# A change to a kernel

A Trainium2 kernel in raw Bass. Each change is traced through the code before it is run; then its result is given, and at the end why.

## The inputs

From the reference program:

~~~python
D_MODEL = 1024
BATCH = 1
SEQ = 512
DEPTH = 1
DEC_BATCH = 1
DEC_SEQ = 64
PAST_LEN = 512
CHUNK = 64
WINDOW = 128
WIN_CHUNKS = WINDOW // CHUNK
ATTN_HEADS = 8
ATTN_KV_HEADS = 2
ATTN_GROUP = ATTN_HEADS // ATTN_KV_HEADS
ATTN_HEAD_DIM = 64
RET_HEADS = 4
RET_KEY_DIM = 128
RET_VALUE_DIM = 256
RET_ROPE_BASE = 10000.0
FFN_HIDDEN = ((8 * D_MODEL + 3 * 256 - 1) // (3 * 256)) * 256
PLE_DIM = 256
NORM_EPS = 1e-6
GN_EPS = 1e-5
IN_SIZES = (ATTN_HEADS * ATTN_HEAD_DIM, ATTN_KV_HEADS * ATTN_HEAD_DIM, ATTN_KV_HEADS * ATTN_HEAD_DIM,
            RET_HEADS * RET_KEY_DIM, RET_HEADS * RET_KEY_DIM, RET_HEADS * RET_VALUE_DIM,
            RET_HEADS * RET_VALUE_DIM, D_MODEL, D_MODEL)
D_IN = sum(IN_SIZES)
kernel_name = 'swa_sink_retention_hybrid_stream_step'
_drawn_inputs = setup_inputs
def setup_inputs(seed: int = 0) -> dict:
    key = jax.random.key(seed)
    ks = jax.random.split(key, 24)
    f32 = jnp.float32
    n_win = min(WINDOW, PAST_LEN)
    def nrm(k, shape, scale):
        return jax.random.normal(k, shape, f32) * scale
    def gain(k):
        return 1.0 + nrm(k, (DEPTH, D_MODEL), 0.01)
    return {
        'x_prompt': nrm(ks[0], (BATCH, SEQ, D_MODEL), 1.0),
        'x_sample': nrm(ks[1], (DEC_BATCH, DEC_SEQ, D_MODEL), 1.0),
        'p_prompt': nrm(ks[2], (DEPTH, BATCH, SEQ, PLE_DIM), 1.0),
        'p_sample': nrm(ks[3], (DEPTH, DEC_BATCH, DEC_SEQ, PLE_DIM), 1.0),
        'cache_attn_k': nrm(ks[4], (DEPTH, DEC_BATCH, n_win, ATTN_KV_HEADS, ATTN_HEAD_DIM), 1.0),
        'cache_attn_v': nrm(ks[5], (DEPTH, DEC_BATCH, n_win, ATTN_KV_HEADS, ATTN_HEAD_DIM), 1.0),
        'state_ret': nrm(ks[6], (DEPTH, DEC_BATCH, RET_HEADS, RET_KEY_DIM, RET_VALUE_DIM), 0.5),
        'g_mix_pre': gain(ks[7]),
        'w_in': nrm(ks[8], (DEPTH, D_MODEL, D_IN), D_MODEL ** -0.5),
        'attn_sinks': nrm(ks[9], (DEPTH, ATTN_HEADS), 1.0),
        'w_branch_attn': nrm(ks[10], (DEPTH, ATTN_HEADS * ATTN_HEAD_DIM, D_MODEL), (ATTN_HEADS * ATTN_HEAD_DIM) ** -0.5),
        'w_branch_ret': nrm(ks[11], (DEPTH, RET_HEADS * RET_VALUE_DIM, D_MODEL), (RET_HEADS * RET_VALUE_DIM) ** -0.5),
        'w_out': nrm(ks[12], (DEPTH, D_MODEL, D_MODEL), D_MODEL ** -0.5),
        'g_mix_post': gain(ks[13]),
        'g_ffn_pre': gain(ks[14]),
        'w_ffn_gate': nrm(ks[15], (DEPTH, D_MODEL, FFN_HIDDEN), D_MODEL ** -0.5),
        'w_ffn_up': nrm(ks[16], (DEPTH, D_MODEL, FFN_HIDDEN), D_MODEL ** -0.5),
        'w_ffn_down': nrm(ks[17], (DEPTH, FFN_HIDDEN, D_MODEL), FFN_HIDDEN ** -0.5),
        'g_ffn_post': gain(ks[18]),
        'w_ple_proj': nrm(ks[19], (DEPTH, PLE_DIM, D_MODEL), PLE_DIM ** -0.5),
        'w_ple_gate': nrm(ks[20], (DEPTH, D_MODEL, D_MODEL), D_MODEL ** -0.5),
    }
def setup_inputs(seed=0):
    import zlib
    import numpy as np
    out = dict(_drawn_inputs(seed))
    spreads = {}
    factors = {'g_mix_pre': 3.462,
     'attn_sinks': 8.0,
     'g_mix_post': 6.909,
     'g_ffn_pre': 7.156,
     'g_ffn_post': 8.0}
    for name, (base, spread) in spreads.items():
        noise = np.random.default_rng([zlib.crc32(name.encode()), seed]).standard_normal(out[name].shape)
        drawn = base * np.exp(spread * noise) if base else spread * noise
        out[name] = __import__('jax').numpy.asarray(drawn.astype(out[name].dtype))
    for name, factor in factors.items():
        out[name] = (out[name] * factor).astype(out[name].dtype)
    return out
~~~

## The kernel

This version passes the check below. Parts that the changes do not touch are left out, as marked.

~~~python
from contextlib import ExitStack
import numpy as np
import concourse.bass as bass
from concourse import mybir
F32 = mybir.dt.float32
F32R = mybir.dt.float32r
ALU = mybir.AluOpType
ACT = mybir.ActivationFunctionType
P = 128
D = 1024
SEQ, DEC = 512, 64
ROWS = SEQ + DEC
# ... lines 13 to 15 left out
KD = D // P
HEADS, KV, HD = 8, 2, 64
GROUP = HEADS // KV
# ... lines 19 to 21 left out
FFN = 2816
FT = FFN // P
# ... lines 24 to 43 left out
U_OUT, J_OUT = U_MRG2 + 8, J_MRG2 + 8
# ... lines 45 to 114 left out
PLAIN = 3
QUART = KD // 2 * P
HT, HP = 3, HALF // 3
PRODUCTS = 7
# ... lines 119 to 121 left out
PA0, PS1, PS2, PA1, PS4, PS3, PB1 = range(PRODUCTS)
# ... lines 123 to 126 left out
def event_order():
# ... lines 128 to 135 left out
        order += [("prod", i, t) for i in tiles if i >= PLAIN for t in range(PRODUCTS)]
# ... lines 137 to 139 left out
    return order + split("gate", range(4)) + both("gate", range(4, KD))
def use_order():
    order = [("out", c) for c in range(KD)] + [("ffn", n) for n in range(2 * PLAIN)]
    for g, tiles in enumerate(GROUPS):
        order += [("prod", i, t) for i in tiles if i >= PLAIN for t in range(PRODUCTS)]
        order += [("down", KD * g + c) for c in range(KD)]
    return order + [("gate", c) for c in range(KD)]
EVENTS = event_order()
EVENT = {e: n + 1 for n, e in enumerate(EVENTS)}
def last_event(u):
    return EVENT[u] if u[0] == "prod" else EVENT[u + (1,)]
def weight_places():
    quarter, made, freed = {}, {}, {}
# ... lines 153 to 161 stand in the diff
        q += size
    return quarter, made, freed
QUARTER, MADE, FREED = weight_places()
def raw_places():
    place, count, freed = {}, {}, {}
    used = [U_OUT - 1, U_OUT, 0, 0]
# ... lines 168 to 174 stand in the diff
        place[u], count[u], freed[u] = s, 32 * loads[s], used[s]
        used[s] = MADE[("prod", u[1], PRODUCTS - 1)] if u[0] == "prod" else MADE[u]
        r += 1
    return place, count, freed
RAW, LOADS, RAW_FREED = raw_places()
def bank_turns():
# ... lines 181 to 183 left out
    for e in EVENTS:
        if e[0] == "prod":
# ... lines 186 to 207 left out
def encoder_layer(nc, x_p, x_s, p_p, p_s, cache_k, cache_v, state_in, g_mix_pre, w_in, sinks_in,
                  w_ba, w_br, w_out, g_mix_post, g_ffn_pre, w_fg, w_fu, w_fd, g_ffn_post, w_pp, w_pg,
                  table_in, scratch, y_p, y_s, k_p, v_p, r_p, k_s, v_s, r_s):
    with ExitStack() as ctx:
        base = (nc.sbuf_base + 63) // 64 * 64
        cursor = [base]
        def place(name, shape, dt=F32, at=None):
            size = int(np.prod(shape[1:])) * 4
            if at is None:
                at = cursor[0]
                cursor[0] += (size + 31) // 32 * 32
            assert at + size <= nc.sbuf_usable_end, (name, at + size, nc.sbuf_usable_end)
            return nc.alloc_sbuf_tensor_at(name, shape, dt, offset=at)
        def sem(name):
            return ctx.enter_context(nc.semaphore(name))
        tab = place("tab", [P, T_COLS])
        rot = place("rot", [P, 2, ROWS])
        ident = tab[:, T_ID:T_ID + P]
# ... lines 226 to 233 stand in the diff
        zt = place("zt", [P, 2, ROWS])
        ta = place("ta", [P, ROWS])
        tb = place("tb", [P, ROWS])
        ph_at = cursor[0]
# ... lines 238 to 260 left out
        cursor[0] = f_at
# ... lines 262 to 297 left out
        yh = place("yh", [P, KD, ROWS], F32R, at=c_at)
        ml = place("ml", [P, KD, ROWS], F32R, at=e_at)
        yl = place("yl", [P, KD, ROWS], F32R, at=d_at)
# ... lines 301 to 305 left out
        fl_at = fh_at + f_tiles * ROWS * 4
        fh = place("fh", [P, f_tiles, ROWS], F32R, at=fh_at)
        fl = place("fl", [P, f_tiles, ROWS], F32R, at=fl_at)
# ... lines 309 to 316 stand in the diff
        whi_p = place("whi_p", [P, KP, D], F32R)
        wlo_p = place("wlo_p", [P, KP, D], F32R)
        cursor[0] = fh_at
        yt = place("yt", [P, 2, HALF])
        y_row = place("y_row", [P, 4, HT, P])
# ... lines 322 to 327 stand in the diff
        cursor[0] = base + P * 4
        sqacc = place("sqacc", [P, ROWS])
        sq_out = place("sq_out", [P, 2, HALF])
        sq_at = cursor[0]
        sq_res = place("sq_res", [P, 3, HALF])
        assert cursor[0] <= base + (T_COLS + 2 * ROWS) * 4
        kept = place("kept", [P, 4, HALF], at=kept_at)
# ... lines 335 to 347 left out
        cache_in = sem("cache_in")
        loaded = [sem(f"loaded{s}") for s in range(4)]
# ... lines 350 to 355 stand in the diff
        init_done = sem("init_done")
        gain_t, gain_ready, sinks_ready = sem("gain_t"), sem("gain_ready"), sem("sinks_ready")
# ... lines 358 to 378 left out
        sq_ready, sq_added, sqr_ready, sqr_added = sem("sq_ready"), sem("sq_added"), sem("sqr_ready"), sem("sqr_added")
# ... lines 380 to 386 left out
        gate_ready, u3_ready, f_ready, f_hi, f_lo = (
            sem("gate_ready"), sem("u3_ready"), sem("f_ready"), sem("f_hi"), sem("f_lo"))
# ... lines 389 to 403 left out
        wpg_v = w_pg[0].rearrange("(k p) n -> p k n", p=P)
# ... lines 405 to 412 left out
        def raw_of(s):
            return raw[:, s, :] if s < 2 else raw2[:, s - 2, :]
        def hi_of(q):
# ... lines 416 to 421 stand in the diff
            return ap.rearrange("p (h n) -> p h n", h=2)
        block = ctx.enter_context(nc.Block())
        @block.sync
        def _(sp):
            def load(vs, parts):
                v, s = vs
                wait(sp, lo_ready, 2 * v + s - 1)
                assert len(parts) == 2
                for dst, src in parts:
                    sp.dma_start(dst, src).then_inc(loaded[s], 16)
# ... lines 432 to 444 left out
            def x_quarter(q):
# ... lines 446 to 448 left out
                sp.dma_start(x_row[0:DEC, RT - 1, cols], x_s[0][:, cols]).then_inc(x_in[q], 16)
# ... lines 450 to 473 left out
            def load_two(u, view, col, k0=0, ks=KD):
                s = RAW[u]
                if u in (("out", 2), ("out", 3)):
                    sp.wait_ge(unit_done, U_OUT)
                else:
                    sp.wait_ge(lo_ready, RAW_FREED[u])
                slot = raw_of(s).rearrange("p (k n) -> p k n", n=P)
                first = (ks + 1) // 2
                sp.dma_start(slot[:, 0:first, :], view[:, k0:k0 + first, col:col + P]).then_inc(loaded[s], 16)
                sp.dma_start(slot[:, first:ks, :], view[:, k0 + first:k0 + ks, col:col + P]).then_inc(loaded[s], 16)
            for c in range(4):
                load_two(("out", c), wo_v, P * c)
            sp.wait_ge(m_ready, KD)
            for k in range(KP):
                sp.dma_start(raw_p[:, k, :], wpp_v[:, k, :]).then_inc(ple_in, 16)
            for c in range(4, KD):
                load_two(("out", c), wo_v, P * c)
            for n in range(2 * PLAIN):
                load_two(("ffn", n), (wfg_v, wfu_v)[n % 2], P * (n // 2))
            for g, tiles in enumerate(GROUPS):
                for i in tiles:
                    if i >= PLAIN:
                        load_two(("prod", i, 0), wfg_v, P * i)
# ... lines 497 to 504 stand in the diff
                if h == 0:
                    sp.dma_start(y_p[0][0:HALF, at].rearrange("(i p) n -> p i n", p=HP), y_row[0:HP, q, :, :]
                                 ).then_inc(y_out[q], 16)
                else:
                    whole = HALF + 2 * HP
                    sp.dma_start(y_p[0][HALF:whole, at].rearrange("(i p) n -> p i n", p=HP), y_row[0:HP, q, 0:2, :]
                                 ).then_inc(y_out[q], 16)
                    sp.dma_start(y_p[0][whole:SEQ, at], y_row[0:SEQ - whole, q, 2, :]).then_inc(y_out[q], 16)
                    sp.dma_start(y_s[0][:, at], y_row[SEQ - whole:HP, q, 2, :]).then_inc(y_out[q], 16)
            for q in range(4):
                sp.wait_ge(y_out[q], Y_SENT[q])
        @block.tensor
        def _(pe):
# ... lines 518 to 527 left out
            def run_unit(vs, wa, rhs, ks=KD, k0=0, first=True, last=True, ready=None,
# ... lines 529 to 532 left out
                pe.wait_ge(lo_ready, 2 * v + s + 1)
# ... lines 534 to 549 left out
            def run_pair(units, jobs, rhs, ready, lag, before=None, tail=None):
                for step in range(KD + lag):
                    for n, k in ((0, step), (1, step - lag)):
# ... lines 553 to 559 left out
                        if k == 0:
                            wait(pe, acc_free[a], w)
                            pe.wait_ge(lo_ready, 2 * v + s + 1)
# ... lines 563 to 598 left out
            run_pair((unit(U_KV), unit(U_KV + 1)), (unit(J_KV), unit(J_KV + 1)), (xh, xl),
                     ready=lambda k: pe.wait_ge(xl_ready, k + 1), lag=3,
                     before=lambda k: x_transposes(k + 3) if 0 < k < KD - 3 else None, tail=first_factor)
# ... lines 602 to 731 left out
            seen = [0]
            def done(ins, e):
                seen[0] += 1
# ... lines 735 to 740 stand in the diff
                return hi[:, s % 2, at:at + P], lo[:, s % 2, at:at + P]
            def triple(e, weights, x_h, x_l, first, last):
                (w_h, w_l), bank = weights, bank_of(e)
# ... lines 744 to 746 left out
            def open_bank(e):
# ... lines 748 to 750 left out
                elif b == PB1:
# ... lines 752 to 757 left out
            def half_unit(kind, c, h, x_h, x_l, ks=KD, ready=None, hooks={}):
                e = (kind, c, h)
                pe.wait_ge(lo_ready, MADE[(kind, c)])
# ... lines 761 to 769 left out
            def several(kind, jobs, x_h, x_l, ks=KD, ready=None, hooks={}):
                for k in range(ks):
                    if ready is not None:
                        ready(k)
                    for c, h in jobs:
                        e = (kind, c, h)
                        if k == 0:
                            pe.wait_ge(lo_ready, MADE[(kind, c)])
                            open_bank(e)
                        ins = triple(e, weight((kind, c), k), x_h[:, k, cols(h)], x_l[:, k, cols(h)], k == 0, k == ks - 1)
                        if k == ks - 1:
                            done(ins, e)
                    if k in hooks:
                        hooks[k]()
            def half_sums_of(h, ready):
                pe.wait_ge(*ready)
                for i in range(HT):
                    at = h * HALF + i * HP
                    ins = nc.tensor.matmul(side[h][0:HP, HALF + i:HALF + i + 1], sqacc[:, at:at + HP], ones[:, 0:1],
                                           start=True, stop=True)
                ins.then_inc(half_sums[h], 1)
            def half_factor(h, n):
                pe.wait_ge(half_rstd[h], n + 1)
                for i in range(HT):
                    ins = nc.tensor.matmul(side[h][:, i * HP:(i + 1) * HP],
                                           rstd[0:HP, HT * h + i:HT * h + i + 1].to_broadcast([HP, P]),
                                           ident[0:HP, 0:HP], start=True, stop=True)
                ins.then_inc(half_bcast[h], 1)
            several("out", ((0, 0), (0, 1)), yh, ml, ready=lambda k: pe.wait_ge(m_lo, k + 1))
# ... lines 799 to 828 left out
            several("ffn", [(n, 0) for n in range(4)], yh, yl, ready=lambda k: pe.wait_ge(y_lo, k + 1))
            ple_units(range(PLE_FIRST, KD))
            several("ffn", ((0, 1), (1, 1)), yh, yl, ready=lambda k: pe.wait_ge(y_lo, KD + k + 1))
# ... lines 832 to 840 left out
            def product(i, t):
                e = ("prod", i, t)
                pe.wait_ge(lo_ready, MADE[e])
                if i == PLAIN and t in (PS1, PS2, PS3, PB1):
                    pe.wait_ge(t_lo, (PS1, PS2, PS3, PB1).index(t) + 1)
# ... lines 846 to 850 left out
            def f_wait(i):
                pe.wait_ge(f_lo, (3, 4, 6)[i] if i < PLAIN else PLAIN + i + 1)
            for g, tiles in enumerate(GROUPS):
# ... lines 854 to 858 left out
                several("down", ((c0, 0), (c0, 1)), fh, fl, ks, ready=lambda k: f_wait(tiles[k]))
                for c in range(c0 + 1, c0 + (KD if g < 2 else 4)):
                    for h in range(2):
                        half_unit("down", c, h, fh, fl, ks)
            for c in range(c0 + 4, c0 + KD):
                half_unit("down", c, 0, fh, fl, ks)
            half_unit("down", c0 + 4, 1, fh, fl, ks, hooks={4: lambda: half_sums_of(0, (sq_added, 24))})
            half_unit("down", c0 + 5, 1, fh, fl, ks, hooks={1: lambda: half_factor(0, 2)})
            half_unit("down", c0 + 6, 1, fh, fl, ks)
            half_unit("down", c0 + 7, 1, fh, fl, ks)
            def y_transposes(n):
                pe.wait_ge(y_ready, n + 1)
                wait(pe, y_rows, n - 1)
                for i in range(HT):
                    ins = nc.tensor.transpose(side[n % 2][0:HP, i * P:(i + 1) * P],
# ... lines 874 to 881 stand in the diff
                                                             5: lambda: y_transposes(3)})
            half_unit("gate", 4, 0, yh, yl, hooks={1: lambda: y_transposes(4), 4: lambda: y_transposes(5)})
            half_unit("gate", 4, 1, yh, yl, hooks={1: lambda: y_transposes(6), 3: lambda: y_transposes(7),
                                                   5: lambda: y_transposes(8)})
            for c in range(5, KD):
                for h in range(2):
                    half_unit("gate", c, h, yh, yl, hooks={4: lambda: y_transposes(2 * c + h - 1)})
# ... lines 889 to 891 left out
        def _(act):
            def split_hi(vs, n=KD * P):
                v, s = vs
                act.wait_ge(loaded[s], 32 * (v + 1))
                wait(act, unit_done, 2 * v + s - 1)
                nc.scalar.activation(whi[:, s, 0:n], raw[:, s, 0:n], ACT.Copy).then_inc(hi_ready, 1)
# ... lines 898 to 922 left out
            def row_factor(n):
                act.wait_ge(bcast_done, n + 1)
                nc.scalar.activation(rb[:, :], small[:, 0:ROWS], ACT.Copy).then_inc(rb_ready, 1)
# ... lines 926 to 928 left out
            for k in range(KP):
                act.wait_ge(xt_copied, KD + k + 1)
                nc.scalar.activation(ph[:, k, :], (ta, tb)[k][:, :], ACT.Copy).then_inc(ph_ready, 1)
# ... lines 932 to 934 left out
            nc.scalar.activation(va[0:DEC, RT, :], att[0:DEC, SEQ:SEQ + P], ACT.Copy).then_inc(va_rows, 1)
            nc.scalar.activation(k_row[:, 0, :], small[:, 1024:1152], ACT.Copy)
            nc.scalar.activation(k_row[0:DEC, 1, :], small[0:DEC, 1152:1280], ACT.Copy).then_inc(kv_rows, 1)
            split_hi(unit(U_HEAD))
            split_hi(unit(U_HEAD + 1))
            def att_piece(piece, g, b):
# ... lines 941 to 948 left out
                elif piece == "B":
                    if 0 in tiles:
                        act.wait_ge(att_t, n + 1)
                        nc.scalar.activation(prob_t[:, 0, 0:GROUP * nq], att[:, 0:GROUP * nq], ACT.Copy).then_inc(att_t0, 1)
                    else:
                        act.sem_inc(att_t0, 1)
                elif piece == "C":
# ... lines 956 to 958 left out
                    nc.scalar.activation(o_att[64 * g:64 * g + 64, :, span(P * b, nq)], src, ACT.Copy).then_inc(att_out, 1)
            def head_job(t, h):
                w, a = unit(J_HEAD + t, 6, h)
                if t in (0, 2):
# ... lines 963 to 967 left out
                    nc.scalar.activation(tb[64:128, :], zt[0:64, a, :], ACT.Copy).then_inc(swap_ready, 1)
# ... lines 969 to 1000 left out
            def gate(w, a, dst):
# ... lines 1002 to 1008 left out
            nc.scalar.activation(v_st[:, 0, :], cva[:, :], ACT.Copy).then_inc(cache_staged, 1)
            def branch_parts(tiles):
                for k in tiles:
                    dst, src = (ah[:, k, :], o_att[:, k, :]) if k < GROUP else \
                        (rh[:, k - GROUP, :], o_ret[:, k - GROUP, :])
                    nc.scalar.activation(dst, src, ACT.Copy).then_inc(branch_hi, 1)
# ... lines 1015 to 1036 left out
            def merged(c):
                act.wait_ge(m_ready, c + 1)
                settled()
                nc.scalar.activation(yh[:, span(c, 1), :].rearrange("p a n -> p (a n)"), ta[:, :], ACT.Copy).then_inc(m_hi, 1)
            with act.Fori(0, 4) as c:
                for n in range(4):
# ... lines 1043 to 1046 left out
                    if n >= 2:
                        w, a = unit(J_MRG + n, 4, c)
                        act.wait_ge(m_ready, c + 1)
                        gate(w, a, sig[:, span(c, 1), n - 2, :].rearrange("p a n -> p (a n)"))
            with act.Fori(0, 3) as c:
# ... lines 1052 to 1057 stand in the diff
                elif u in (("out", 2), ("out", 3)):
                    act.wait_ge(unit_done, U_OUT)
                elif FREED[u] > 0:
                    act.wait_ge(pe_done, FREED[u])
                q = QUARTER[u]
                dst = hi_of(q)
                if u[0] != "prod":
                    n = (down_tiles(u[1]) if u[0] == "down" else KD) * P
                    act.wait_ge(loaded[RAW[u]], LOADS[u])
                    nc.scalar.activation(dst[:, 0:n], raw_of(RAW[u])[:, 0:n], ACT.Copy).then_inc(hi_ready, 1)
                elif u[2] in (PA0, PA1, PB1):
                    part = ("prod", u[1], 1 if u[2] == PB1 else 0)
                    act.wait_ge(loaded[RAW[part]], LOADS[part])
                    at = 0 if u[2] == PA0 else QUART
                    nc.scalar.activation(dst[:, 0:QUART], raw_of(RAW[part])[:, at:at + QUART], ACT.Copy).then_inc(hi_ready, 1)
                else:
                    act.wait_ge(s_ready, 4 * (u[1] - PLAIN) + S_STEP[u[2]] + 1)
                    nc.scalar.activation(dst[:, 0:QUART], s_sum[:, S_STEP[u[2]], :], ACT.Copy).then_inc(hi_ready, 1)
# ... lines 1076 to 1080 left out
            def out_tile(c, h):
                e = ("out", c, h)
                act.wait_ge(pe_done, EVENT[e])
# ... lines 1084 to 1086 left out
                else:
                    n = SQUARES.index((c, h))
                    wait(act, sq_added, n - 1)
                    dst = sq_out[:, n % 2, :]
                nc.scalar.activation(dst, bank_of(e), ACT.Square).then_inc(bank_read[BANK[e]], 1)
            for c in range(4):
# ... lines 1093 to 1095 left out
                if c == 1:
                    act.wait_ge(ple_in, 32)
                    for k in range(KP):
                        nc.scalar.activation(whi_p[:, k, :], raw_p[:, k, :], ACT.Copy).then_inc(ple_hi, 1)
# ... lines 1100 to 1107 left out
            def y_high(k, h, src, n, ready):
                act.wait_ge(ready, n + 1)
                nc.scalar.activation(yh[:, k, cols(h)], src[:, k, cols(h)], ACT.Copy).then_inc(y_hi, 1)
            def ple_tile(c, h):
                e = ("ple", c, h)
                act.wait_ge(pe_done, EVENT[e])
                nc.scalar.activation(proj[:, c, cols(h)], bank_of(e), ACT.Copy).then_inc(bank_read[BANK[e]], 1)
# ... lines 1115 to 1144 left out
            def gate_silu(i, h):
                e = ("ffn", 2 * i, h)
                act.wait_ge(pe_done, EVENT[e])
                if i > 0:
                    before = ("ffn", 2 * i - 1, h)
                    act.wait_ge(bank_read[BANK[before]], TURN[before] + 1)
                nc.scalar.activation(tb[:, cols(h)], bank_of(e), ACT.Silu).then_inc(bank_read[BANK[e]], 1)
            def f_half(i, h):
                e = ("ffn", 2 * i + 1, h)
                act.wait_ge(bank_read[BANK[e]], TURN[e] + 1)
                nc.scalar.activation(fh[:, i, cols(h)], ta[:, cols(h)], ACT.Copy).then_inc(f_hi, 1)
            def t_high(t):
                act.wait_ge(t_ready, 4)
                nc.scalar.activation(th[:, t], t_full(t), ACT.Copy).then_inc(t_hi, 1)
# ... lines 1159 to 1186 left out
            def copy_out(e, dst):
                act.wait_ge(pe_done, EVENT[e])
                nc.scalar.activation(dst, bank_of(e), ACT.Copy).then_inc(bank_read[BANK[e]], 1)
            def f_high(i):
                act.wait_ge(f_ready, i - PLAIN + 1)
                nc.scalar.activation(fh[:, i - GROUPS[group_of(i)][0], :], ta[:, :], ACT.Copy).then_inc(f_hi, 1)
            def product_out(i, t, first, last):
# ... lines 1194 to 1202 left out
                if t == PS3:
                    for p in (PA1, PS4):
                        gate = ("prod", i, p)
                        act.wait_ge(bank_read[BANK[gate]], TURN[gate] + 1)
# ... lines 1207 to 1226 left out
            def down_square(c, h):
                e = ("down", 2 * KD + c, h)
# ... lines 1229 to 1231 left out
                else:
                    n = SQUARES.index((c, h))
                    act.wait_ge(sq_added, len(SQUARES) + max(n - 1, 0))
                    dst = sq_out[:, n % 2, :]
                nc.scalar.activation(dst, wd[:, c, cols(h)], ACT.Square).then_inc(sq_ready, 1)
            for c in range(4):
# ... lines 1238 to 1259 stand in the diff
                y_high(k, 1, res2, KD + k, res_done)
            def gate_out(n):
                e = Y_ORDER[n]
                act.wait_ge(pe_done, EVENT[e])
# ... lines 1264 to 1270 stand in the diff
                nc.scalar.activation(y_row[0:HP, n % 4, :, :].rearrange("p i n -> p (i n)"), side[n % 2][0:HP, 0:HT * P],
                                     ACT.Copy).then_inc(y_rows, 1)
            for n in range(4):
# ... lines 1274 to 1288 left out
        def _(dve):
            def settled():
                dve.sem_inc(dve_passed, 1)
            def split_lo(vs, n=KD * P):
                v, s = vs
                dve.wait_ge(hi_ready, 2 * v + s + 1)
                nc.vector.tensor_tensor(wlo[:, s, 0:n], raw[:, s, 0:n], whi[:, s, 0:n].bitcast(F32),
                                        ALU.subtract).then_inc(lo_ready, 1)
# ... lines 1297 to 1306 left out
            for k in range(KD + 1):
# ... lines 1308 to 1310 left out
                if k > 0:
                    dve.wait_ge(xt_copied, k)
                    dve.wait_ge(xh_ready, k)
                    nc.vector.scalar_tensor_tensor(xl[:, k - 1, :], x_t[:, k - 1, :], gains[:, k - 1:k],
                                                   xh[:, k - 1, :].bitcast(F32), ALU.mult, ALU.subtract).then_inc(xl_ready, 1)
# ... lines 1316 to 1344 left out
            for k in range(KP):
                dve.wait_ge(xt_copied, KD + k + 1)
                dve.wait_ge(ph_ready, k + 1)
                nc.vector.tensor_tensor(pl[:, k, :], (ta, tb)[k][:, :], ph[:, k, :].bitcast(F32),
                                        ALU.subtract).then_inc(pl_ready, 1)
# ... lines 1350 to 1400 left out
            def ret_piece(piece, c, r, slot):
# ... lines 1402 to 1426 left out
                elif piece == "N":
                    dve.wait_ge(ret_grstd, n + 1 + CREDIT)
                    dve.wait_ge(ret_C, n + 1 + CREDIT - earlier_use(c))
                    nc.vector.tensor_scalar(o_norm[:, c % 2, :], ret_o, moments[:, 0:1], grstd[:, 0:1],
                                            ALU.subtract, ALU.mult).then_inc(ret_norm, 1)
                elif piece == "C":
# ... lines 1433 to 1436 left out
                    gate = gr[:, span(slot, 1), :, at:at + size].rearrange("p a e n -> p (a e) n")
                    nc.vector.tensor_tensor(dst, src, gate, ALU.mult).then_inc(ret_gated, 1)
# ... lines 1439 to 1482 left out
            def branch_parts(tiles):
                for k in tiles:
                    dst, hi, src = (al[:, k, :], ah[:, k, :], o_att[:, k, :]) if k < GROUP else \
                        (rl[:, k - GROUP, :], rh[:, k - GROUP, :], o_ret[:, k - GROUP, :])
                    dve.wait_ge(branch_hi, k + 1)
                    nc.vector.tensor_tensor(dst, src, hi.bitcast(F32), ALU.subtract).then_inc(branch_lo, 1)
# ... lines 1489 to 1501 left out
            def gated(u, j, per, c, n, slot, col):
# ... lines 1503 to 1505 left out
                gate = sig[:, span(slot, 1), n, :].rearrange("p a (h n) -> p (a h) n", h=2)
                nc.vector.tensor_tensor(halves((tb, mb)[n][:, :]), acc_of(a), gate, ALU.mult).then_inc(acc_free[a], 1)
# ... lines 1508 to 1511 left out
            def merged_lo(c):
                dve.wait_ge(m_hi, c + 1)
                dst = ml[:, span(c, 1), :].rearrange("p a n -> p (a n)")
                hi = yh[:, span(c, 1), :].bitcast(F32).rearrange("p a n -> p (a n)")
                nc.vector.tensor_tensor(dst, ta[:, :], hi, ALU.subtract).then_inc(m_lo, 1)
# ... lines 1517 to 1539 left out
                w1, a1 = unit(J_MRG2 + 1, 2, c)
                merge_sum(c + 4, w1, a1)
                merged_lo(c + 4)
# ... lines 1543 to 1548 stand in the diff
                dst, high = lo_of(q), hi_of(q).bitcast(F32)
                if u[0] != "prod":
                    n = (down_tiles(u[1]) if u[0] == "down" else KD) * P
                    src = raw_of(RAW[u])
                else:
                    n = QUART
                    if u[2] in (PA0, PA1):
                        src = raw_of(RAW[("prod", u[1], 0)])[:, (0 if u[2] == PA0 else QUART):]
                    elif u[2] == PB1:
                        src = raw_of(RAW[("prod", u[1], 1)])[:, QUART:]
                    else:
                        src = s_sum[:, S_STEP[u[2]], :]
                nc.vector.tensor_tensor(dst[:, 0:n], src[:, 0:n], high[:, 0:n], ALU.subtract).then_inc(lo_ready, 1)
            for c in range(2, 4):
                lo(("out", c))
            def add_square(c, h):
# ... lines 1565 to 1567 left out
                wait(dve, sq_added, n)
                nc.vector.tensor_tensor(sqacc[:, cols(h)], sqacc[:, cols(h)], sq_out[:, n % 2, :], ALU.add).then_inc(sq_added, 1)
            for c in range(4):
# ... lines 1571 to 1573 left out
                if c == 2:
                    for k in range(KP):
                        dve.wait_ge(ple_hi, k + 1)
                        nc.vector.tensor_tensor(wlo_p[:, k, :], raw_p[:, k, :], whi_p[:, k, :].bitcast(F32),
                                                ALU.subtract).then_inc(ple_lo, 1)
# ... lines 1579 to 1601 left out
            def y_low(k, h, src, m):
                dve.wait_ge(y_hi, 2 * KD * m + KD * h + k + 1)
                nc.vector.tensor_tensor(yl[:, k, cols(h)], src[:, k, cols(h)], yh[:, k, cols(h)].bitcast(F32),
                                        ALU.subtract).then_inc(y_lo, 1)
# ... lines 1606 to 1652 left out
            def f_half(i, h, n):
                gate, up_ = ("ffn", 2 * i, h), ("ffn", 2 * i + 1, h)
                dve.wait_ge(bank_read[BANK[gate]], TURN[gate] + 1)
                dve.wait_ge(pe_done, EVENT[up_])
                wait(dve, f_lo, (0, 1, 0, 3, 2, 4)[n])
                nc.vector.tensor_tensor(ta[:, cols(h)], bank_of(up_), tb[:, cols(h)], ALU.mult).then_inc(bank_read[BANK[up_]], 1)
            def f_half_low(i, h, n):
                dve.wait_ge(f_hi, n + 1)
                nc.vector.tensor_tensor(fl[:, i, cols(h)], ta[:, cols(h)], fh[:, i, cols(h)].bitcast(F32),
                                        ALU.subtract).then_inc(f_lo, 1)
            def t_sum(t):
                lower, upper = slice(0, KD // 2), slice(KD // 2, KD)
                if t in (1, 3):
                    dve.wait_ge(t_ready, t)
                    nc.vector.scalar_tensor_tensor(t_full(t), t_full(t // 2), -1.0, wide[:, upper, cols((1 - t // 2) % 2)],
                                                   ALU.mult, ALU.subtract).then_inc(t_ready, 1)
# ... lines 1669 to 1698 left out
            def sum_of(i, t):
                a, b = (("prod", i, n) for n in range(2))
                for part in (a, b):
                    dve.wait_ge(loaded[RAW[part]], LOADS[part])
# ... lines 1703 to 1706 left out
                if t in (PS2, PS4):
                    dve.wait_ge(s_ready, 4 * (i - PLAIN) + S_STEP[t])
# ... lines 1709 to 1732 left out
            def f_low(i):
                dve.wait_ge(f_hi, PLAIN + i + 1)
                n = i - GROUPS[group_of(i)][0]
                nc.vector.tensor_tensor(fl[:, n, :], ta[:, :], fh[:, n, :].bitcast(F32), ALU.subtract).then_inc(f_lo, 1)
            def u_sums(i):
# ... lines 1738 to 1740 left out
                dve.wait_ge(pe_done, EVENT[p6])
# ... lines 1742 to 1744 left out
            def gate_sum(i):
                p5, p2, p3 = (("prod", i, t) for t in (PS1, PA1, PS4))
                dve.wait_ge(bank_read[BANK[p5]], TURN[p5] + 1)
                dve.wait_ge(pe_done, EVENT[p3])
                nc.vector.tensor_tensor(zt[:, 1, cols(0)], bank_of(p2), kept[:, 0, :], ALU.add).then_inc(bank_read[BANK[p2]], 1)
                nc.vector.tensor_tensor(zt[:, 1, cols(1)], bank_of(p3), kept[:, 1, :], ALU.add).then_inc(bank_read[BANK[p3]], 1)
            def up_late(i):
                p7 = ("prod", i, PS3)
                dve.wait_ge(pe_done, EVENT[p7])
                nc.vector.tensor_tensor(kept[:, 3, :], bank_of(p7), kept[:, 2, :], ALU.add).then_inc(u3_ready, 1)
                nc.vector.tensor_tensor(up[:, cols(1)], bank_of(p7), kept[:, 1, :], ALU.add).then_inc(bank_read[BANK[p7]], 1)
            def f_out(i):
                n = i - PLAIN
                p4, p7 = ("prod", i, PB1), ("prod", i, PS3)
                dve.wait_ge(pe_done, EVENT[p4])
# ... lines 1760 to 1763 left out
                dve.wait_ge(f_lo, PLAIN + i)
# ... lines 1765 to 1780 left out
            for g, tiles in enumerate(GROUPS):
# ... lines 1782 to 1787 left out
                if g < 2:
                    for c in range(KD):
                        for h in range(2):
                            e = ("down", c0 + c, h)
                            if g == 1:
                                dve.wait_ge(pe_done, EVENT[e])
# ... lines 1794 to 1799 left out
            def down_out(c, h):
                e = ("down", 2 * KD + c, h)
                dve.wait_ge(pe_done, EVENT[e])
                nc.vector.tensor_tensor(wd[:, c, cols(h)], bank_of(e), wd[:, c, cols(h)], ALU.add
                                        ).then_inc(bank_read[BANK[e]], 1)
            def add_down_square(c, h):
                n = SQUARES.index((c, h))
                dve.wait_ge(sq_ready, DOWN_SQUARE[(c, h)])
                dve.wait_ge(sq_added, len(SQUARES) + n)
                nc.vector.tensor_tensor(sqacc[:, cols(h)], sqacc[:, cols(h)], sq_out[:, n % 2, :], ALU.add).then_inc(sq_added, 1)
            for c in range(4):
                for h in range(2):
                    down_out(c, h)
# ... lines 1813 to 1821 stand in the diff
            dve.wait_ge(back_in, 32 * KD)
            for k in range(KD):
                scale(k, 0, wd, 2)
                if k > 0:
                    residual(k - 1, 0, wd, res2, 3 * KD, 1, res_done)
                if k > 1:
# ... lines 1828 to 1847 stand in the diff
                if k > 0:
                    residual(k - 1, 1, wd, res2, 3 * KD, 1, res_done)
                if k > 1:
# ... lines 1851 to 1854 left out
            for n, e in enumerate(Y_ORDER):
                _, c, h = e
                dve.wait_ge(bank_read[BANK[e]], TURN[e] + 1)
                wait(dve, y_t, n - 1)
                nc.vector.tensor_tensor(yt[:, n % 2, :], tb[:, cols(n % 2)], proj2[:, c, cols(h)], ALU.mult).then_inc(dve_y, 1)
# ... lines 1860 to 1866 stand in the diff
                pool.sem_inc(pool_passed, 1)
            for s_ in (ret_kst, ret_qd, ret_A, ret_sd, ret_kd, ret_B, ret_state, ret_grstd, ret_norm, ret_C,
# ... lines 1869 to 2018 left out
~~~

## The check

Each version is built for the chip and then run in the instruction-level simulator with its race detector on. The run must end, and the outputs must be finite and agree with the reference within bounds. A version can fail by a data race, a semaphore race, a deadlock, NaN or inf, wrong values, a read of memory that it has not written, or a refusal by the build. The simulator fills memory that was never written with NaN and refuses most reads of bytes that still belong to an earlier tile. The race detector takes semaphore waits and drains, with what follows from them, as order. Queue order serves between TensorE's matmuls and transposes, except in the row-tile case below; on another engine it does not order a compute instruction's write after an earlier compute instruction's read, whatever the distance. It also counts as data races, when nothing orders them, two engines on one PSUM bank and 32-partition quadrant, reads included; two matmuls from different row tiles of one tiling mode into one bank and quadrant; and two Pool instructions in which different Q7 cores both read or both write the same 16 partitions, the cores being counted from each operand's start partition. A wait on an engine's compute instruction covers its earlier compute instructions. Most reads of SBUF or PSUM bytes last written under another tensor's name are refused, padding included.

## Change 1, to the kernel above

~~~diff
--- before.py
+++ after.py
@@ -153,9 +153,15 @@
     reader = [0] * 8
     q = 0
     for n, u in enumerate(use_order()):
+        made[u] = U_OUT + n + 1
+        if u[0] == "gate":
+            if u[1] >= 4:
+                before = ("down", 2 * KD + u[1])
+                quarter[u], freed[u] = quarter[before], last_event(before)
+            continue
         size = 1 if u[0] == "prod" else 2
         q += q % size
-        quarter[u], made[u] = q % 8, U_OUT + n + 1
+        quarter[u] = q % 8
         freed[u] = max(reader[(q + i) % 8] for i in range(size))
         for i in range(size):
             reader[(q + i) % 8] = last_event(u)
@@ -168,7 +174,7 @@
     loads = [U_OUT // 2, U_OUT // 2, 0, 0]
     r = 0
     for u in use_order():
-        if u[0] == "prod" and u[2] > 1:
+        if u[0] == "prod" and u[2] > 1 or u[0] == "gate" and u[1] >= 4:
             continue
         s = r % 4
         loads[s] += 1
@@ -226,8 +232,10 @@
         gains = place("gains", [P, 4 * KD])
         ones = place("ones", [P, P])
         sinks = place("sinks", [P, HEADS])
+        raw_at = cursor[0]
         raw = place("raw", [P, 2, KD * P])
         whi = place("whi", [P, 2, KD * P], F32R)
+        wlo_at = cursor[0]
         wlo = place("wlo", [P, 2, KD * P], F32R)
         kept_at = cursor[0]
         rb = place("rb", [P, ROWS])
@@ -309,8 +317,10 @@
         t_low_part = place("t_low_part", [P, 2, KD // 2, HALF], at=fh_at + PLAIN * ROWS * 4)
         t_high_part = place("t_high_part", [P, 2, KD // 2, HALF], at=fl_at + PLAIN * ROWS * 4)
         cursor[0] = fl_at + f_tiles * ROWS * 4
+        raw2_at = cursor[0]
         raw2 = place("raw2", [P, 2, KD * P])
         whi2 = place("whi2", [P, 2, KD * P], F32R)
+        wlo2_at = cursor[0]
         wlo2 = place("wlo2", [P, 2, KD * P], F32R)
         cursor[0] = fh_at
         raw_p = place("raw_p", [P, KP, D])
@@ -322,6 +332,11 @@
         th = place("th", [P, 4, KD // 2, HALF], F32R, at=a_at)
         tl = place("tl", [P, 4, KD // 2, HALF], F32R, at=e_at)
         wd = place("wd", [P, KD, ROWS], at=b_at)
+        gate_hi = [place("gate_hi0", [P, 2, KD * P], F32R, at=ph_at), place("gate_hi1", [P, 2, KD * P], F32R, at=kept_at)]
+        raw_lo = place("raw_lo", [P, 2, KD * P], F32R, at=raw_at)
+        raw2_lo = place("raw2_lo", [P, 2, KD * P], F32R, at=raw2_at)
+        wlo_raw = place("wlo_raw", [P, 2, KD * P], at=wlo_at)
+        wlo2_raw = place("wlo2_raw", [P, 2, KD * P], at=wlo2_at)
         res2 = place("res2", [P, KD, ROWS], at=a_at)
         proj2 = place("proj2", [P, KD, ROWS], at=e_at)
         s_sum = place("s_sum", [P, 4, QUART], at=ph_at)
@@ -350,6 +365,7 @@
         hi_ready, lo_ready, unit_done = sem("hi_ready"), sem("lo_ready"), sem("unit_done")
         acc_free = [sem("acc_free0"), sem("acc_free1")]
         gate_sig = [sem("gate_sig0"), sem("gate_sig1")]
+        gate_in = sem("gate_in")
         ple_in, ple_hi, ple_lo = sem("ple_in"), sem("ple_hi"), sem("ple_lo")
         pe_done = sem("pe_done")
         bank_read = [sem(f"bank_read{b}") for b in range(PRODUCTS)]
@@ -416,6 +432,18 @@
             return (whi if q < 4 else whi2)[:, q // 2 % 2, q % 2 * QUART:]
         def lo_of(q):
             return (wlo if q < 4 else wlo2)[:, q // 2 % 2, q % 2 * QUART:]
+        def gate_raw(c):
+            if c < 4:
+                return raw_of(RAW[("gate", c)])
+            s = QUARTER[("gate", c)] // 2
+            return (wlo_raw if s < 2 else wlo2_raw)[:, s % 2, :]
+        def gate_high(c):
+            return gate_hi[c // 2][:, c % 2, :] if c < 4 else hi_of(QUARTER[("gate", c)])
+        def gate_low(c):
+            if c < 4:
+                s = RAW[("gate", c)]
+                return (raw_lo if s < 2 else raw2_lo)[:, s % 2, :]
+            return lo_of(QUARTER[("gate", c)])
         def t_full(t):
             return (t_low_part if t < 2 else t_high_part)[:, t % 2]
         def halves(ap):
@@ -497,8 +525,12 @@
                         load_two(("prod", i, 1), wfu_v, P * i)
                 for c in range(KD):
                     load_two(("down", KD * g + c), wfd_v, P * c, k0=tiles[0], ks=len(tiles))
-            for c in range(KD):
+            for c in range(4):
                 load_two(("gate", c), wpg_v, P * c)
+            for c in range(4, KD):
+                sp.wait_ge(pe_done, FREED[("gate", c)])
+                slot = gate_raw(c).rearrange("p (k n) -> p k n", n=P)
+                sp.dma_start(slot, wpg_v[:, :, P * c:P * (c + 1)]).then_inc(gate_in, 16)
             for n, (_, c, h) in enumerate(Y_ORDER):
                 at, q = slice(c * P, (c + 1) * P), n % 4
                 sp.wait_ge(y_rows, n + 1)
@@ -735,6 +767,8 @@
                 assert EVENT[e] == seen[0], e
                 ins.then_inc(pe_done, 1)
             def weight(u, k):
+                if u[0] == "gate":
+                    return gate_high(u[1])[:, k * P:(k + 1) * P], gate_low(u[1])[:, k * P:(k + 1) * P]
                 q = QUARTER[u]
                 s, at = q // 2, q % 2 * QUART + k * P
                 hi, lo = (whi, wlo) if s < 2 else (whi2, wlo2)
@@ -874,8 +908,8 @@
                                               yt[:, n % 2, i * HP:(i + 1) * HP], ident)
                 ins.then_inc(y_t, 1)
             several("gate", ((0, 0), (1, 0)), yh, yl, ready=lambda k: pe.wait_ge(y_lo, 2 * KD + k + 1),
-                    hooks={2: lambda: half_sums_of(1, (sq_added, 28)), 4: lambda: half_factor(1, 2)})
-            several("gate", ((2, 0), (3, 0)), yh, yl)
+                    hooks={5: lambda: half_sums_of(1, (sq_added, 28))})
+            several("gate", ((2, 0), (3, 0)), yh, yl, hooks={0: lambda: half_factor(1, 2)})
             several("gate", ((0, 1), (1, 1)), yh, yl, ready=lambda k: pe.wait_ge(y_lo, 3 * KD + k + 1),
                     hooks={5: lambda: y_transposes(0)})
             several("gate", ((2, 1), (3, 1)), yh, yl, hooks={1: lambda: y_transposes(1), 3: lambda: y_transposes(2),
@@ -1052,6 +1086,16 @@
                 split_hi(unit(U_MRG2 + 2, 2, c), n=GROUP * P)
                 split_hi(unit(U_MRG2 + 3, 2, c))
                 merged(c + 4)
+            def gate_operand(c):
+                if c < 2:
+                    act.wait_ge(lo_ready, MADE[("prod", FT - 1, PB1)])
+                elif c < 4:
+                    act.wait_ge(f_lo, PLAIN + FT)
+                else:
+                    act.wait_ge(gate_in, 16 * (c - 3))
+                if c < 4:
+                    act.wait_ge(loaded[RAW[("gate", c)]], LOADS[("gate", c)])
+                nc.scalar.activation(gate_high(c), gate_raw(c), ACT.Copy).then_inc(hi_ready, 1)
             def hi(u):
                 if u in (("out", 0), ("out", 1)):
                     act.wait_ge(unit_done, U_OUT - 1 + u[1])
@@ -1238,22 +1282,21 @@
                 down_square(c, 0)
                 down_square(c, 1)
                 hi(("down", 2 * KD + c + 4))
+            gate_operand(0)
             for c in range(4, KD):
                 down_square(c, 0)
+                if c < 7:
+                    gate_operand(c - 3)
             down_square(4, 1)
-            hi(("gate", 0))
             y_high(0, 0, res2, 0, res_done)
             y_high(1, 0, res2, 1, res_done)
             down_square(5, 1)
-            hi(("gate", 1))
             y_high(2, 0, res2, 2, res_done)
             y_high(3, 0, res2, 3, res_done)
             down_square(6, 1)
-            hi(("gate", 2))
             y_high(4, 0, res2, 4, res_done)
             y_high(5, 0, res2, 5, res_done)
             down_square(7, 1)
-            hi(("gate", 3))
             y_high(6, 0, res2, 6, res_done)
             y_high(7, 0, res2, 7, res_done)
             for k in range(KD):
@@ -1264,7 +1307,7 @@
                 wait(act, y_ready, n - 1)
                 nc.scalar.activation(tb[:, cols(n % 2)], bank_of(e), ACT.Sigmoid).then_inc(bank_read[BANK[e]], 1)
                 if e[2] == 1 and e[1] < 4:
-                    hi(("gate", e[1] + 4))
+                    gate_operand(e[1] + 4)
             def y_rows_out(n):
                 act.wait_ge(y_t, n + 1)
                 wait(act, y_out[n % 4], Y_BEFORE[n])
@@ -1543,6 +1586,9 @@
             with dve.Fori(0, 3) as c:
                 merge_second(c, False)
             merge_second(3, True)
+            def gate_operand(c):
+                dve.wait_ge(hi_ready, MADE[("gate", c)])
+                nc.vector.tensor_tensor(gate_low(c), gate_raw(c), gate_high(c).bitcast(F32), ALU.subtract).then_inc(lo_ready, 1)
             def lo(u):
                 dve.wait_ge(hi_ready, MADE[u])
                 q = QUARTER[u]
@@ -1813,9 +1859,12 @@
                     if c > 0:
                         add_down_square(c, h)
                 lo(("down", 2 * KD + c + 4))
+            gate_operand(0)
             for c in range(4, KD):
                 down_out(c, 0)
                 add_down_square(c, 0)
+                if c < 7:
+                    gate_operand(c - 3)
             half_var_of(0, 2)
             down_out(4, 1)
             add_down_square(4, 1)
@@ -1828,20 +1877,16 @@
                     y_low(k - 2, 0, res2, 1)
                 if k == 1:
                     down_out(5, 1)
-                    lo(("gate", 0))
                 elif k == 3:
                     add_down_square(5, 1)
                     down_out(6, 1)
-                    lo(("gate", 1))
                 elif k == 6:
                     add_down_square(6, 1)
                     down_out(7, 1)
-                    lo(("gate", 2))
             residual(KD - 1, 0, wd, res2, 3 * KD, 1, res_done)
             y_low(KD - 2, 0, res2, 1)
             add_down_square(7, 1)
             y_low(KD - 1, 0, res2, 1)
-            lo(("gate", 3))
             half_var_of(1, 2)
             for k in range(KD):
                 scale(k, 1, wd, 2)
@@ -1860,7 +1905,7 @@
                 dve.wait_ge(dve_y, n + 1)
                 nc.vector.tensor_tensor(yt[:, n % 2, :], yt[:, n % 2, :], res2[:, c, cols(h)], ALU.add).then_inc(y_ready, 1)
                 if h == 1 and c < 4:
-                    lo(("gate", c + 4))
+                    gate_operand(c + 4)
         @block.gpsimd
         def _(pool):
             def settled():
~~~

### Trace

Step 1, the hunks in order.
- `weight_places`: `made` is set for every unit. Gates leave the quarter ring; gates 4 to 7 take `quarter` and `freed` from `("down", 2 * KD + c)`.
- `raw_places`: gates 4 to 7 get no raw slot.
- Placement: `raw_at`, `wlo_at`, `raw2_at`, `wlo2_at`; new names `gate_hi0` (at `ph_at`), `gate_hi1` (at `kept_at`), `raw_lo`, `raw2_lo`, `wlo_raw`, `wlo2_raw`, all over old bytes.
- New semaphore `gate_in`.
- Helpers `gate_raw`, `gate_high`, `gate_low`.
- SP: gates 0 to 3 by `load_two`; gates 4 to 7 by one DMA each into `gate_raw(c)`, counted on `gate_in`.
- PE: `weight` takes the gate buffers; the `half_sums_of(1, ...)` hook moves to k = 5, `half_factor(1, 2)` into the next `several`.
- ACT and DVE: `gate_operand` replaces `hi`/`lo` for gates, and gates 0 to 3 come earlier.

Step 2, counting. `made[u] = U_OUT + n + 1` follows use order: downs 16 to 23, then gates 0 to 7. ACT calls `hi(("down", 2 * KD + c + 4))` for c = 0..3, then `gate_operand` 0, 1, 2, 3, then 4 to 7 in `gate_out`. DVE has the same order. So `dve.wait_ge(hi_ready, MADE[("gate", c)])` counts ACT's matching copy, and PE's `MADE[(kind, c)]` on `lo_ready` matches too.

Step 3, slots of gates 4 to 7. Eight downs of size 2 over eight quarters make downs 20 to 23 the last holders of the four slots, and no unit takes a quarter after them. `last_event` gives `("down", 20 + j, 1)`, the second half, which PE runs after the first. Matmuls complete in order, so `sp.wait_ge(pe_done, FREED[("gate", c)])` covers the last read of both the hi and the lo slot. The DMA overwriting `wlo` bytes is ordered.

Step 4, in-place subtraction. For c < 4, `gate_raw` is a slot of `raw` or `raw2` and `gate_low` is the same slot of `raw_lo` or `raw2_lo`, the same bytes. Would the name change break a read? ACT and DVE read under `raw` or `raw2`, where the DMA wrote; DVE writes `raw_lo` or `raw2_lo`, and PE reads that name. For c >= 4 the DMA writes `wlo_raw` or `wlo2_raw`, both engines read that name, DVE writes `wlo` or `wlo2`, and PE reads what DVE wrote. Input and output elements coincide exactly, and DVE's subtraction waits through `hi_ready` for ACT's read. The output dtype is F32R, as `lo` had. Names are consistent.

Step 5, `gate_hi0`, 2 * 1024 * 4 = 8192 bytes at `ph_at`, exactly `s_sum` (4 * 512 * 4). ACT waits `lo_ready >= MADE[("prod", FT - 1, PB1)]`. PB1 is the last product; every `s_sum` copy by ACT raised a `hi_ready` that an earlier DVE `lo` awaited, and DVE's own reads precede. That wait closes it.

Step 6, `gate_hi1`, 8192 bytes at `kept_at`: `rb` 0 to 2304, `zt` to 6912, `ta` to 9216, `tb` to 11520. It covers `rb`, `zt` and 1280 bytes of `ta`; `tb`, used by the sigmoids, starts beyond its end. ACT waits `f_lo >= PLAIN + FT` = 25. The plain halves give 6 and tiles 3 to 21 give 19, total 25, so the last `f_low` has read `ta`. `kept` and `zt` readers feed that last tile. In the printed final phase ACT does not copy into `rb`; whether `scale` uses `rb` or `ta` is in left-out lines, and no fault is taken from it.

Step 7, circular waits. ACT `gate_operand(0)` needs `loaded[RAW[("gate", 0)]]`; SP's `load_two` needs `lo_ready` for down 20, made by DVE in its c = 0 trip. Trip c = 4: ACT `down_square(4, 0)` needs DVE `down_out(4, 0)`, which stands before DVE `gate_operand(1)`; ACT's `gate_operand(1)` follows that square. Trip c = 6: `gate_operand(3)` follows `down_square(6, 0)` and `add_down_square(6, 0)` on the two engines. No cycle. For PE, `sq_added >= 28` is reached by `add_down_square(7, 1)`, issued after `y_low(6, 0)` and before `y_low(7, 0)`. At k = 5 PE has needed only six of those `y_low`, and `half_var_of(1, 2)` then gets its sums. `half_factor` comes one `several` later, still before the unit that waits `3 * KD + k + 1`. This does not hang.

Step 8, the loads of gates 4 to 7:
`sp.wait_ge(pe_done, FREED[("gate", c)])`
`sp.dma_start(slot, wpg_v[:, :, P * c:P * (c + 1)]).then_inc(gate_in, 16)`
and on ACT `act.wait_ge(gate_in, 16 * (c - 3))`.
c = 4 expects 16, c = 5 expects 32, c = 6 expects 48, c = 7 expects 64. Can the wait for 16 be met by another DMA's increments? SP issues the c = 5 DMA once `pe_done` reaches event `("down", 21, 1)`. Nothing makes it await the c = 4 DMA's completion, nor ACT's `gate_operand(4)`, which comes only after the sigmoid of `("gate", 0, 1)`. PE runs downs 20 to 23 at h = 1 with no dependence on `gate_in`. So all four DMAs can be in flight on the one semaphore.

Step 9, does queue order rescue it? The Trainium skill's DMA page says completion is not FIFO per issuing engine, that the 16 comes as separate steps from engines finishing independently, and that two DMAs in flight on one semaphore let an earlier threshold pass before the earlier transfer has landed; it asks for one semaphore per in-flight slot. So `gate_in >= 16` can be met by, say, 10 steps of c = 4 and 6 of c = 5. The same holds at 32 and 48; only 64 is a total.

Step 10, is there a second barrier? For c >= 4 `gate_operand` skips the `loaded` wait, so `gate_in` is the only order before ACT reads `wlo_raw` or `wlo2_raw`. The other printed loads differ: `loaded[s]` is per slot, its pair is awaited as a full 32, and reuse is gated by `lo_ready`. `y_out` has four semaphores with each next send behind `Y_BEFORE`; `ple_in` is awaited once for 32. No line closes the `gate_in` case.

Step 11, weighing. Space, names, slot release and progress hold as far as printed. The fault is the semaphore: partial waits on `gate_in` with several unordered DMAs counting on it. It is met as soon as the c = 5 DMA is issued while c = 4's wait is open, which the waits permit on every schedule. The attendant data race on `wlo_raw` or `wlo2_raw` is a consequence of it, ranked second. The forecast is a semaphore race; the doubt is whether the detector takes one queue's DMAs as completing in order.

Verdict before the run: it fails with a semaphore race (chance of passing: 17 in 100).

### Result

The version failed with a semaphore race.

~~~text
SemaphoreRace: Activation (I-9071) waits for semaphore $121 gate_in >= 16, which can be met by SP (I-680) (incremented it to 16) and also by SP (I-686) (incremented it to 64): on hardware the wait may pass after either.
~~~

## Trying a fix

Step 8 found it. Activation's I-9071 is `gate_operand(4)`, waiting `gate_in >= 16`; SP's I-680 and I-686 fit the first and fourth gate loads, whose order gives 16 and 64. Each load needs its own count: four semaphores, each awaited at 16, keep the loads concurrent and the slots unchanged.

~~~diff
--- before.py
+++ after.py
@@ -366,5 +366,5 @@
         acc_free = [sem("acc_free0"), sem("acc_free1")]
         gate_sig = [sem("gate_sig0"), sem("gate_sig1")]
-        gate_in = sem("gate_in")
+        gate_in = [sem(f"gate_in{s}") for s in range(4)]
         ple_in, ple_hi, ple_lo = sem("ple_in"), sem("ple_hi"), sem("ple_lo")
         pe_done = sem("pe_done")
@@ -531,5 +531,5 @@
                 sp.wait_ge(pe_done, FREED[("gate", c)])
                 slot = gate_raw(c).rearrange("p (k n) -> p k n", n=P)
-                sp.dma_start(slot, wpg_v[:, :, P * c:P * (c + 1)]).then_inc(gate_in, 16)
+                sp.dma_start(slot, wpg_v[:, :, P * c:P * (c + 1)]).then_inc(gate_in[c - 4], 16)
             for n, (_, c, h) in enumerate(Y_ORDER):
                 at, q = slice(c * P, (c + 1) * P), n % 4
@@ -1093,5 +1093,5 @@
                     act.wait_ge(f_lo, PLAIN + FT)
                 else:
-                    act.wait_ge(gate_in, 16 * (c - 3))
+                    act.wait_ge(gate_in[c - 4], 16)
                 if c < 4:
                     act.wait_ge(loaded[RAW[("gate", c)]], LOADS[("gate", c)])
~~~

Each `gate_in[c - 4]` receives one DMA's 16 and is awaited once at 16, so no other load can meet the wait. SP still waits for the last PE reader before each load, so slots and progress stay as traced. Three more semaphores may strain the total. The larger doubt is a hidden fault: left-out final-phase lines such as `scale` may touch bytes under `gate_hi1`. The printed orders hold, so a pass is more likely. Chance of passing: 77 in 100.

The patched version passed the check.

The run confirms that one semaphore per load removes the race, and no fault hidden behind it showed; the patched version was not run on a chip. The patch cures the fault: each wait asks for the full 16 of its own DMA. It adds no wait and gives up no overlap and no part of the change, at the price of three more semaphores.

## Why change 1 failed

The rule is in the message and in the Trainium skill's DMA page: with several unordered DMAs in flight, a wait for part of a shared total does not name the DMA that has landed; the page asks for one semaphore per in-flight slot. Before the change gates 4 to 7 went through `load_two`, where ACT awaits each slot's pair in full and `lo_ready` holds back the slot's next load. On a chip ACT, which has no other wait for that load, could copy stale bytes of `wlo_raw` or `wlo2_raw`; the page measured such stale reads on trn2.

The trace in hindsight. Steps 8 to 10 decided it. The result settles step 11's doubt: the detector does not take one queue's DMAs as completing in order.

Step 7's "PE has needed only six of those `y_low`" holds: at k = 5 the ready hook has waited for `2 * KD + 6`. It also places `add_down_square(7, 1)` after `y_low(6, 0)`, the seventh. It leaves unsaid that this seventh needs no later PE work, which the no-hang conclusion rests on; the conclusion holds.

Step 6 left `scale`'s buffers open because those lines are left out; the patched version has the same placement and passed. Step 11's race on `wlo_raw` or `wlo2_raw` is the same fault's effect, and the patched version's run reported none.

To carry over. Where a change puts several DMAs on one semaphore and waits for partial totals, check that every increment a wait does not count is ordered after that wait, or after the increments that it counts. If not, add that order or give each in-flight load its own semaphore; issuing the DMAs on one queue does not supply the order.
